# A change to a kernel

A Trainium2 kernel in raw Bass. Each change is traced through the code before it is run; then its result is given, and at the end why.

## The inputs

From the reference program:

~~~python
D_MODEL = 1024
BATCH = 1
SEQ = 1024
DEPTH = 1
DEC_BATCH = 8
DEC_SEQ = 1
PAST_LEN = 2048
PAGE_SIZE = 128
H_A = 4
HD_A = 64
G_B = 4
CHUNK_B = 128
W_B = 256
H_C = 4
HD_C = 64
DILATED_PAIRS = ((128, 1), (512, 4), (2048, 16))
WINDOW_C = 2048
N_BUCKETS = 32
MAX_DIST = 2048
POOL_WINDOWS = (2, 4, 8, 16)
G_D = 4
C_D = 64
POOL_BUF = 15
N_BRANCH = 4
MIX_W = 256
Q_BLOCK = 128
D_IN = 3 * H_A * HD_A + H_A + 2 * W_B + 3 * H_C * HD_C + G_D * C_D
N_EXPERTS = 16
N_GROUPS = 4
TOP_K = 2
D_EXPERT = 256
ALPHA = (2 * DEPTH) ** 0.25
BETA = (8 * DEPTH) ** -0.25
LN_EPS = 1e-5
NEG_INF = -1e30
kernel_name = 'hybrid_fox_gmlp_dilated_pool_moe_step'
~~~

The reference program's inputs, by name, type and shape:

~~~text
x_prompt: float32 [1, 1024, 1024]
x_sample: float32 [8, 1, 1024]
cache_k_a: float32 [1, 160, 128, 4, 64]
cache_v_a: float32 [1, 160, 128, 4, 64]
cache_logf_a: float32 [1, 160, 128, 4]
state_k_c: float32 [1, 8, 2048, 4, 64]
state_v_c: float32 [1, 8, 2048, 4, 64]
state_pool_d: float32 [1, 8, 15, 256]
page_table: int32 [8, 16]
w_in: float32 [1, 1024, 2308]
b_forget: float32 [1, 4]
sgu_ln_g: float32 [1, 256]
sgu_ln_b: float32 [1, 256]
w_spatial: float32 [1, 4, 128, 128]
b_spatial: float32 [1, 4, 128]
t5_table: float32 [32, 4]
w_pool: float32 [1, 4, 64, 64]
pool_scale: float32 [1, 256]
w_gate: float32 [1, 1024, 4096]
b_gate: float32 [1, 4, 1024]
w_branch: float32 [1, 4, 256, 1024]
w_out: float32 [1, 1024, 1024]
ln1_g: float32 [1, 1024]
ln1_b: float32 [1, 1024]
w_router: float32 [1024, 16]
b_router: float32 [16]
w1: float32 [1, 16, 1024, 256]
w3: float32 [1, 16, 1024, 256]
w2: float32 [1, 16, 256, 1024]
ln2_g: float32 [1, 1024]
ln2_b: float32 [1, 1024]
~~~

## The kernel

This version passes the check below. Parts that the changes do not touch are left out, as marked.

~~~python
import math
from contextlib import ExitStack
import numpy as np
import concourse.bass as bass
# ... lines 5 to 10 stand in the diff
ACT = mybir.ActivationFunctionType
AX = mybir.AxisListType
P = 128
D = 1024
KD = D // P
SEQ = 1024
NT = SEQ // P
NB = 8
TOK = SEQ + NB
CH = TOK // 3
PAST = 2048
PAGES = PAST // P
H = 4
HD = 64
W = 256
NE = 16
NG = 4
FE = 256
ALPHA = 2.0 ** 0.25
EPS = 1e-5
NEG = -1e30
SCALE = HD ** -0.5
WINDOWS = (2, 4, 8, 16)
DILATED = ((128, 1), (512, 4), (2048, 16))
NBUCK = 32
OVER = (2 * TOK - 2) // P
SLOTS = (NE + OVER) * P
TBW = SEQ + P
WM = D + W
CHUNKS = {"uv": (772, 512), "qka": (0, 512), "vfa": (512, 260), "qkc": (1284, 512), "vpd": (1796, 512)}
ORDER = ("uv", "vfa", "qka", "qkc", "vpd")
TILE_ORDER = (8, 0, 1, 2, 3, 4, 5, 6, 7)
RORDER = (8, 0, 1, 2, 3, 4, 5, 6, 7)
VFA_ORDER = (2, 3, 4, 5, 6, 7, 0, 1)
PROJECTED = ([("uv", t) for t in TILE_ORDER] + [("vfa", NT)] + [("vfa", t) for t in VFA_ORDER[:2]] + [("qka", NT)]
             + [("vfa", t) for t in VFA_ORDER[2:]]
             + [("qka", t) for t in TILE_ORDER[1:]] + [("qkc", NT), ("vpd", NT)]
             + [(c, t) for c in ("qkc", "vpd") for t in TILE_ORDER[1:]])
MERGED = (1, 3, 2, 0)
OUT_SLOT = {1: 0, 3: 1, 2: 2, 0: 3}
SC = {"qka": 0, "vfa": 512, "qkc": 772, "vpd": 1284}
SW = 1796
def rows(t):
    return P if t < NT else NB
def build(nc, a):
    ctx = ExitStack()
    with ctx:
        names = [0]
        BASE = 16512
        def at(off, shape, dt=F32):
            names[0] += 1
            return ctx.enter_context(placed(nc, f"b{names[0]}_{off}", shape, dt, BASE + off))
        sems = {}
        GOES_ON = {
            "hid": ("sc", 64), "h": ("sc_free", 64), "hs": ("ex", 64), "htr": ("pv", 16), "hT": ("evicted", 45),
            "xtr": ("proj", 45), "xh": ("pt0", 64), "xl": ("ks", 16), "w13h": ("kq", 8), "w13l": ("dv", 24),
            "w2h": ("sgd", 96), "w2l": ("wsplit", 64), "hl": ("mlo", 10), "dna": ("tb_mm", 2), "down": ("tb_src", 2), "ya": ("obT", 9), "yb": ("dT", 9),
            "fdma": ("lfg", 128), "selfd": ("lfg", 160), "kc": ("lfg", 192), "sinit": ("idx", 1), "self": ("wsp_m", 4), "selfs": ("tbl", 48),
            "vdma2": ("kdma0", 128), "vdma3": ("kdma1", 128), "vc0": ("lfg", 704), "vc1": ("vc1", 0),
            "plg": ("po_mm", 6), "lgT": ("oDn", 6), "sel16": ("fb", 1),
            "os": ("softplus", 2), "x2": ("v_done", 1), "vo": ("lpre", 1), "heads": ("ltot", 1),
        }
        def S(name):
            name = GOES_ON.get(name, (name, 0))[0]
            if name not in sems:
                sems[name] = ctx.enter_context(nc.semaphore(name))
            return sems[name]
        def N(name, count):
            return GOES_ON[name][1] + count
        TOKB = KD * TOK * 4
        XT, OT, MT, RING = 0, TOKB, 2 * TOKB, 3 * TOKB
        RINGB = TOKB + 8192
        QK = RING + RINGB
        VR = QK + 16384
        PD = VR + 8192
        BI = PD + 8192
        TMP = BI + 16384
        xT = at(XT, [P, KD, TOK])
        oT = at(OT, [P, 4, 2, TOK])
        mT = at(MT, [P, KD, TOK])
        w_ring = at(RING, [P, 2, KD, 512])
        uv = at(QK, [P, NT + 1, 512])
        qT = at(QK, [P, 2, SEQ])
        kT = at(QK + 8192, [P, 2, SEQ])
        va = at(VR, [P, NT, W])
        vp = at(VR, [P, NT, 512])
        fb = at(BI, [P, H, SEQ])
        tb = at(BI, [P, H, SEQ])
        gbB = at(BI, [P, 2, W])
        st_s = at(BI + 5120, [P, W])
        wsp = at(BI + 2048, [P, 4, P])
        trilB = at(BI + 4096, [P, P])
        s_nat = at(TMP, [P, SW])
        o = TMP + SW * 4
# ... lines 105 to 111 stand in the diff
        faz = at(o, [P, NT + 1, H]); o += 144
        fae = at(o, [P, NT + 1, H]); o += 144
        fal = at(o, [P, NT + 1, H]); o += 144
        lf = at(o, [P, NT + 1, H]); o += 144
        lpre = at(o, [P, H, NT]); o += 128
        st6 = at(o, [P, 2, 6]); o += 48
        mv = at(o, [P, NT + 1, 2]); o += 80
        rs = at(o, [P, NT + 1]); o += 48
        rs2 = at(o, [P, NT + 1]); o += 48
        swb = at(o, [P, 2, 4]); o += 32
        am = at(o, [P, 8]); o += 32
        asum = at(o, [P, 8]); o += 32
        arec = at(o, [P, 8]); o += 32
        lgb = at(o, [P, 32]); o += 128
        psc = at(o, [P, 2]); o += 16
        idx = at(o, [P, NB, 4], U32); o += 128
        bC = at(o, [P, 4, H]); o += 64
        sel = at(o, [P, H]); o += 16
        selfs = at(o, [P, 2, H]); o += 32
        mx = at(o, [P, 32]); o += 128
        mcol = at(o, [P, 1]); o += 16
        one = at(o, [P, 1]); o += 16
        mrow = at(o, [P, 32]); o += 128
        dsum = at(o, [P, 32]); o += 128
        drec = at(o, [P, 32]); o += 128
        ltot = at(o, [P, 32]); o += 128
        assert BASE + o <= 229368, BASE + o
        o = MT
        o += 8192
        lfg = at(o, [P, NB, 16, H]); o += 2048
        lfs = at(o, [P, 2, NB, 16, H]); o += 4096
        ptb = at(o, [P, NB], I32); o += 32
        ptk = at(o, [P, 4]); o += 16
        bNew = at(o, [P, 1]); o += 32
        trisA = at(o, [P, P]); o += 512
        tri_neg = at(o, [P, P]); o += 512
        ones_neg = at(o, [P, P]); o += 512
        fT = at(o, [P, P]); o += 512
        lfh = at(o, [P, H, NT]); o += 128
        assert o <= MT + 24576 and MT + 24576 + KD * 260 * 4 <= RING
        pA, pC = at(TMP, [P, NB * 17 * H + 32]), at(TMP + 2304, [P, NB * 4 * H + 32])
        sA = pA[:, 0:NB * 17 * H].rearrange("p (b r h) -> p b r h", b=NB, h=H)
        sC = pC[:, 0:NB * 4 * H].rearrange("p (b r h) -> p b r h", b=NB, h=H)
        decay = at(TMP + 2944, [P, NB, 16, H])
        v_new = at(TMP + 4992, [P, 2, W])
        assert 4992 + 2 * W * 4 <= SW * 4
        qA, qC, vo = at(NAT, [P, 2, W]), at(NAT + 2048, [P, W]), at(NAT + 3072, [P, W])
        OB = TOKB // 4
        def key_tile(s):
            return key_tiles[1 if s % 2 else 0 if s <= 8 else 2]
        key_tiles = [at(QK + n * OB, [P, 8, W]) for n in (2, 3, 0)]
        value_tiles = [at(o, [P, 8, W]) for o in (QK, OT + OB, QK + OB, OT + 3 * OB)]
        kc = at(RING + TOKB + 4 * WM, [P, 3, W])
        vc = [at(OT + OB + 4096 * u, [P, 3, W]) for u in range(2)]
        assert 4 * WM + 3 * W * 4 <= 8192
        halves = [at(PSB, [P, SEQ]), at(PSB + 4096, [P, SEQ])]
        pbuf = [halves + [at(OT + 2 * (TOKB // 4) + o, [P, SEQ]) for o in (0, 4096)],
                halves + [at(MT, [P, SEQ]), at(MT + 4096, [P, SEQ])]]
        pT_even, pT_odd = at(RING + TOKB, [P, NT, 2 * P]), at(PD, [P, NT, 2 * P])
        def pT_of(br, hh):
            return pT_even if hh == 0 else vp[:, :, W:2 * W] if br else pT_odd
        oh_rev = at(OT, [NBUCK + 1, TBW])
        tb_row = at(PSB, [P, TBW])
        oh_dec = at(OT + 23040, [NBUCK + 1, 4, P])
        t5 = at(OT + 25088, [NBUCK + 1, H])
        bands = at(PSB, [P, 4, 3, P])
        wpb = at(PSB + 6144, [P, 2, P])
        dT = at(RING, [P, 2, TOK])
        sd = at(PSB + 7168, [P, W])
        spool = at(RING + 16384, [P, 16, W])
        ps = ctx.enter_context(nc.psum_tensor("ps", [P, 8, 512], F32))
        def pj_index(chunk, t):
            return PROJECTED.index((chunk, t))
        VFA_DONE = pj_index("vfa", VFA_ORDER[-1]) + 1
        W_FREE = {2: 9, 3: VFA_DONE, 4: 27}
        wS = [[at(RING + TOKB, [P, 4, 512], F32R), at(PSB, [P, 4, 512], F32R)],
              [at(OT + 3 * (TOKB // 4), [P, 4, 512], F32R), at(OT + 2 * (TOKB // 4), [P, 4, 512], F32R)]]
        w_low = [at(RING + 16384 * u, [P, KD, 512], F32R) for u in range(2)]
# ... lines 190 to 273 left out
        for nm, shape, dt in (("before", [P, P], F32), ("ones2", [P, P], F32), ("valid", [P, 9], F32), ("tileno", [P, OVER], F32),
                              ("brow", [P, 16], F32), ("first", [P, 16], F32), ("base", [P, 16], F32), ("token", [P, 9], F32)):
            rt[nm] = at(o, shape, dt)
            o += 4 * int(np.prod(shape[1:]))
# ... lines 278 to 291 left out
        for nm, shape, dt in (("gsc", [P, 9, 4], F32), ("gin", [P, 9, 4], F32), ("gsum", [P, 9], F32), ("grec", [P, 9], F32), ("g0", [P, 9], F32), ("top", [P, 9], F32),
# ... lines 293 to 296 left out
            o += 4 * int(np.prod(shape[1:]))
# ... lines 298 to 312 left out
        def emit_sp2(sp):
# ... lines 314 to 329 left out
            for nm in ("before", "valid", "tileno", "first", "base", "token"):
# ... lines 331 to 435 left out
        def emit_pe2(pe, mm, tr):
            def mm3(out, hi, lo, mhi, mlo, start, stop):
                mm(out, hi, mhi, start=start, stop=False)
                mm(out, hi, mlo, start=False, stop=False)
                return mm(out, lo, mhi, start=False, stop=stop)
# ... lines 441 to 447 left out
            def spread(n):
                pe.wait_ge(S("dmc"), n)
                mm(ps[:, 4, P:P + 32], mcol[0:32, 0:1].to_broadcast([32, P]), ident[0:32, 0:32],
                   start=True, stop=True).then_inc(S("dmb"), 1)
            def total(n):
                pe.wait_ge(S("dsum"), n)
                mm(ps[:, 4, 2 * P:2 * P + 32], one[:, 0:1].to_broadcast([P, P]), dsum[:], start=True, stop=True).then_inc(S("dtot"), 1)
            def values_of_c(b):
# ... lines 456 to 459 left out
                for r in range(4):
                    w = (b * 4 + r) * H
                    m = mm(ps[32 * r:32 * r + 32, 5 + b % 2, 0:W], pC[:, w:w + 32], vc[b % 2][:, r, :] if r < 3 else v_new[:, b % 2, :],
                           start=True, stop=True)
                m.then_inc(S("dv"), 1)
            def values_a(s):
# ... lines 466 to 471 left out
                for r in range(8 + half):
                    a_, g = half * 8 + r, r % 4
                    w = (b * 17 + a_) * H
                    m = mm(ps[32 * g:32 * g + 32, 5 + b % 2, 0:W], pA[:, w:w + 32], value_tiles[s % 4][:, r, :] if r < 8 else v_new[:, b % 2, :],
                           start=(a_ < 4), stop=(a_ >= 13))
                m.then_inc(S("dv"), 1)
            def heads_out(first, b):
# ... lines 479 to 481 left out
                for f in range(2):
                    m = mm(ps[:, 7, 384 + 2 * (NB * f + b):386 + 2 * (NB * f + b)], vo[:, f * P:(f + 1) * P], sel[:, 2 * f:2 * f + 2],
# ... lines 484 to 554 left out
            def part_logits(s):
# ... lines 556 to 559 left out
                for k in range(KD):
                    g = k % 4
                    m = mm(ps[32 * g:32 * g + 32, part_bank(s), 384:384 + r], wr[:, k, :], x1T[:, k, 0:r],
                           start=(k < 4), stop=(k >= 4))
                m.then_inc(S("plg"), 1)
            def logits(s):
# ... lines 566 to 571 left out
                mm(ps[0:r, 6 + batch_of(s) % 2, s * NE:(s + 1) * NE], lgT[:, 0:r], sel16[:], start=True, stop=True
                   ).then_inc(S("lg"), 1)
            def positions(b):
# ... lines 575 to 578 left out
                mm(ps[:, 6 + b % 2, 144:144 + w], rt["before"][:], m_, start=True, stop=True)
                mm(ps[:, 6 + b % 2, 256:256 + w], rt["ones2"][:], m_, start=True, stop=True).then_inc(S("pos"), 1)
# ... lines 581 to 829 left out
        def emit_dve2(dve, link, out_high, last_item):
# ... lines 831 to 987 left out
            dve.tensor_reduce(sel16[:], ident[:].rearrange("p (g j) -> p j g", g=4)[:, 0:NE, :], AX.X, ALU.add).then_inc(S("sel16"), 1)
# ... lines 989 to 1143 left out
                dve.tensor_scalar(rt["to"][:, q % 8:q % 8 + 1], xg[:, u, D + 3:D + 4], 0.0 if e < NE else rt["unused"][:, e - NE:e - NE + 1],
                                  4096.0, ALU.add, ALU.add)
# ... lines 1146 to 1178 left out
            overflow()
            far_slots()
            w13_low(2)
            rows_low(0)
            rows_low(1)
            w13_low(3)
            w2_low(0)
            times(0)
            h_low(0)
            for q in range(NQ):
                if q + 2 < NQ:
                    w13_low(2 * q + 4)
                if q + 1 < NQ:
                    times(q + 1)
                if q + 2 < NQ:
                    rows_low(q + 2)
                    w13_low(2 * q + 5)
                if q + 1 < NQ:
                    w2_low(q + 1)
                    h_low(q + 1)
            def finish(s):
                r = rows(WORDER[s])
                z = acc[0:r, s, 0:D]
                f = fs[0:r, s % 4]
                dve.wait_ge(S("sd"), NT + 1 + s + 2)
                link(dve.reciprocal(f[:, 4:5], f[:, 3:4]))
                dve.wait_ge(S("ln2"), 32)
                link(dve.scalar_tensor_tensor(z, z, f[:, 1:2], ln2[0:r, 0, :], ALU.add, ALU.mult))
                dve.scalar_tensor_tensor(z, z, f[:, 4:5], ln2[0:r, 1, :], ALU.mult, ALU.add).then_inc(S("y_ready"), 1)
            for s in range(NT + 1):
                finish(s)
        def emit_pool2(pool):
            def scatter(slots, s, c, bound, sem):
                r = rows(WORDER[s])
                pool.indirect_dma_start(a["xs"], bass.IndirectOffsetOnAxis(rt[slots][0:r, s, c:c + 1], 0), acc[0:r, s, :], None,
                                        bounds_check=bound, oob_is_err=False).then_inc(S(sem), 16)
            pool.wait_ge(S("xs0"), CLEARED)
            for b, (s0, s1) in enumerate(BATCHES):
                pool.wait_ge(S("near"), b + 1)
                pool.wait_ge(S("x1"), s1)
                for s in range(s0, s1):
                    for c in range(2):
                        scatter("slotS", s, c, NE * P - 1, "scat")
            def add_rows(q):
                u = q % 2
                if q:
                    pool.wait_ge(S(f"ys{1 - u}"), 16 * ((q - 1) // 2 + 1))
                pool.wait_ge(S("ya"), N("ya", q + 1))
                pool.wait_ge(S("yb"), N("yb", q + 1))
                pool.indirect_dma_start(a["yd"], bass.IndirectOffsetOnAxis(rt["to"][:, q % 8:q % 8 + 1], 0), yo[q % 4][:], None,
                                        bounds_check=TOK - 1, oob_is_err=False, compute_op=ALU.add).then_inc(S(f"ys{u}"), 16)
            pool.wait_ge(S("far"), 1)
            for s in range(NT + 1):
                for c in range(2):
                    scatter("slotO", s, c, SLOTS - 1, "scat_far")
            pool.wait_ge(S("xd"), 16 * (NT + 1))
            for q in range(NQ):
                add_rows(q)
        block = ctx.enter_context(nc.Block())
        @block.sync
        def _(sp):
            sp.dma_start(ident[:], a["ident"]).then_inc(S("ident"), 16)
            def load_w(n):
                c0, cw = CHUNKS[ORDER[n]]
                if n >= 2:
                    sp.wait_ge(S("proj"), W_FREE[n])
                for kh in range(2):
                    sp.dma_start(w_ring[:, n % 2, kh * 4:kh * 4 + 4, 0:cw],
                                 a["w_in"][:, kh * 4:kh * 4 + 4, c0:c0 + cw]).then_inc(S(f"w{n % 2}"), 16)
            sp.dma_start(xT[:, :, SEQ:TOK], a["xT"][:, :, SEQ:TOK]).then_inc(S("xs"), 16)
            load_w(0)
            for q in range(4):
                sp.dma_start(xT[:, :, q * 256:q * 256 + 256],
                             a["xT"][:, :, q * 256:q * 256 + 256]).then_inc(S(f"xq{q}"), 16)
            load_w(1)
            sp.dma_start(t5[0:NBUCK, :], a["t5_table"]).then_inc(S("tbl"), 16)
            sp.dma_start(oh_rev[:], a["oh_rev"]).then_inc(S("tbl"), 16)
            sp.dma_start(oh_dec[:], a["oh_dec"]).then_inc(S("tbl"), 16)
# ... lines 1257 to 1263 stand in the diff
            sp.dma_start(trilB[:], a["tril_T"]).then_inc(S("cst"), 16)
            sp.dma_start(bsp[:], a["b_spatial"]).then_inc(S("cst"), 16)
            sp.dma_start(swb[0:NB, 0, :], a["w_spatial_00"].to_broadcast([NB, 4])).then_inc(S("cst"), 16)
            sp.dma_start(swb[0:NB, 1, :], a["b_spatial_0"].to_broadcast([NB, 4])).then_inc(S("cst"), 16)
            sp.dma_start(bNew[:], a["new_mask"]).then_inc(S("cst"), 16)
            sp.dma_start(ptk[:], a["row_group"]).then_inc(S("cst"), 16)
            sp.dma_start(psc[:], a["pool_scale"]).then_inc(S("cst"), 16)
            for b in range(NB):
                sp.dma_start(ptb[:, b:b + 1], a["page_rep"][b].rearrange("(p o) -> p o", o=1)).then_inc(S("cst"), 16)
            load_w(2)
            sp.wait_ge(S("tb_src"), 1)
            sp.dma_start(a["tb_dram"].rearrange("h (r i u) -> (h r) i u", i=H, u=TBW),
                         tb_row[:].rearrange("r (o u) -> r o u", o=1).to_broadcast([P, H, TBW])).then_inc(S("tb_out"), 16)
            def store_nat(chunk, kcol, out, src_out):
                for t in TILE_ORDER[1:]:
                    sp.wait_ge(S("evicted"), pj_index(chunk, t) + 1)
                    sp.dma_start(a[out][t * P:(t + 1) * P, :],
                                 nat[:, t % 2, kcol:kcol + W]).then_inc(S(f"st{t % 2}"), 16)
            def sample_out(chunk, pieces):
                c0, cw = SC[chunk], CHUNKS[chunk][1]
                sp.wait_ge(S("evicted"), pj_index(chunk, NT) + 1)
                sp.dma_start(a["s_dram"][:, c0:c0 + cw], s_nat[0:NB, c0:c0 + cw]).then_inc(S(f"sd_{chunk}"), 16)
                for out, lo in pieces:
                    sp.dma_start(a[out], s_nat[0:NB, lo:lo + W]).then_inc(S("out"), 16)
            def self_scores(br):
                sp.wait_ge(S("self"), N("self", br + 1))
                sp.dma_start(a["self_dram"][br:br + 1, :].rearrange("o (b h) -> (o b) h", h=H), selfs[0:NB, br, :]).then_inc(S("selfs"), 16)
            sp.wait_ge(S("v_done"), 1)
            sp.dma_start(a["vb_s"], uv[0:NB, NT, W:2 * W]).then_inc(S("out_vb"), 16)
            sample_out("vfa", [("v_a_s", 512)])
            sample_out("qka", [("k_a_s", 256)])
            self_scores(0)
            load_w(3)
            sp.wait_ge(S("evicted"), VFA_DONE)
            sp.dma_start(a["v_a_p"].rearrange("(t p) w -> p t w", p=P), va[:]).then_inc(S("out_va"), 16)
            sp.wait_ge(S("lf"), 1)
            sp.dma_start(a["lf_p"].rearrange("(t p) h -> p t h", p=P), lf[:, 0:NT, :]).then_inc(S("out_lf"), 16)
            sp.dma_start(a["lf_s"], lf[0:NB, NT, :]).then_inc(S("out_lf"), 16)
            sp.wait_ge(S("out_lf"), 32)
            sp.dma_start(lgb[:], a["lf_s"].rearrange("b h -> (b h)").rearrange("(o n) -> o n", o=1)
                         .to_broadcast([P, 32])).then_inc(S("lgb"), 16)
            store_nat("qka", W, "k_a_p", None)
            load_w(4)
            sample_out("qkc", [("k_c_s", 1028)])
            sp.wait_ge(S("tb_out"), 16)
            sp.wait_ge(S("pt_free0"), 32)
            sp.wait_ge(S("pt_free1"), 16)
            sp.dma_start(bands[:], a["bands"]).then_inc(S("bands"), 16)
            sp.wait_ge(S("wpb0"), 1)
            for g in range(4):
                lo = 64 * (g % 2)
                sp.dma_start(wpb[lo:lo + 64, g // 2, lo:lo + 64], a["w_pool"][g]).then_inc(S("bands"), 16)
            self_scores(1)
            store_nat("qkc", W, "k_c_p", None)
            sample_out("vpd", [("v_c_s", 1284), ("pd_s", 1540)])
            sp.wait_ge(S("proj"), 37)
            sp.dma_start(spool[0:NB, 0:15, :], a["state_pool"]).then_inc(S("spool"), 16)
            sp.dma_start(spool[0:NB, 15, :], s_nat[0:NB, 1540:1796]).then_inc(S("spool"), 16)
            sp.wait_ge(S("evicted"), pj_index("vpd", NT - 1) + 1)
            sp.dma_start(a["pool_p"], vp[P - 15:P, NT - 1, W:2 * W]).then_inc(S("out_pool"), 16)
            for h in range(H):
                src = a["tb_dram"][h, P - 1:P - 1 + P * (TBW - 1)].rearrange("(p u) -> p u", u=TBW - 1)[:, 0:SEQ]
                sp.dma_start(tb[:, h, :], src).then_inc(S("tb_in"), 16)
            sp.dma_start(a["v_c_p"].rearrange("(t p) w -> p t w", p=P), vp[:, :, 0:W]).then_inc(S("out_vc"), 16)
            emit_sp2(sp)
        @block.tensor
        def _(pe):
            mm = nc.tensor.matmul
            def tr(out, in_, n=P):
                return nc.tensor.transpose(out, in_, ident[0:n, 0:n])
            def project(chunk, t):
                n = ORDER.index(chunk)
                cw = CHUNKS[chunk][1]
                j = pj_index(chunk, t)
                pe.wait_ge(S(f"w{n % 2}"), 32 * (n // 2 + 1))
                if n == 0:
                    pe.wait_ge(S("xs") if t == NT else S(f"xq{t // 2}"), 16)
# ... lines 1341 to 1343 left out
                for k in range(KD):
                    if t == NT:
                        for g in range(4):
                            c = slice(g * cw // 4, (g + 1) * cw // 4)
                            m = mm(ps[32 * g:32 * g + NB, j % 2, 0:cw // 4], xT[:, k, SEQ:TOK], w_ring[:, n % 2, k, c],
                                   start=(k == 0), stop=(k == KD - 1))
                    else:
# ... lines 1351 to 1355 left out
                        mm(ps[:, j % 2, 0:cw], hi, whi, start=(k == 0), stop=False)
                        mm(ps[:, j % 2, 0:cw], hi, wlo, start=False, stop=False)
                        m = mm(ps[:, j % 2, 0:cw], lo, whi, start=False, stop=(k == KD - 1))
# ... lines 1359 to 1366 left out
            for n, (lo, hi) in enumerate(TB_PARTS):
                for h in range(H):
                    m = mm(ps[32 * h:32 * h + 32, 5 + n, 0:hi - lo], t5[:, h:h + 1].to_broadcast([NBUCK + 1, 32]), oh_rev[:, lo:hi],
                           start=True, stop=True)
            m.then_inc(S("tb_mm"), 1)
            for i in range(4):
                m = mm(ps[:, 4, i * H:(i + 1) * H], oh_dec[:, i, :], t5[:], start=True, stop=True)
            m.then_inc(S("tb_mm"), 1)
            def spatial(g):
                if g == 0:
                    pe.wait_ge(S("wsp_m"), 4)
                    pe.wait_ge(S("v_done"), 1)
                    pe.wait_ge(S("tb_src"), 1)
                elif g >= 2:
                    pe.wait_ge(S("ob"), g)
                mm(ps[:, 6 + g % 2, :].rearrange("p (t c) -> p t c", t=NT), wsp[:, g, :],
                   uv[:, 0:NT, W + 64 * g:W + 64 * g + 64], start=True, stop=True).then_inc(S("band_mm"), 1)
            def ob_transposes(*tiles):
                for t in tiles:
                    if t == 0:
                        pe.wait_ge(S("ob"), 5)
                        pe.wait_ge(S("tb_src"), 2)
                    if t >= 2:
                        pe.wait_ge(S("obT"), t - 1)
                    r = rows(t)
                    for f in range(2):
                        m = tr(ps[:, 4 + t % 2, f * P:f * P + r], uv[0:r, t, f * P:(f + 1) * P], r)
                    m.then_inc(S("ob_tr"), 1)
            project("vfa", VFA_ORDER[0])
            project("vfa", VFA_ORDER[1])
            project("qka", NT)
            spatial(0)
            spatial(1)
            project("vfa", VFA_ORDER[2])
            spatial(2)
            spatial(3)
            project("vfa", VFA_ORDER[3])
            ob_transposes(0, 1)
            project("vfa", VFA_ORDER[4])
            ob_transposes(2, 3)
            project("vfa", VFA_ORDER[5])
            ob_transposes(4, 5)
            project("vfa", VFA_ORDER[6])
            ob_transposes(6, 7, 8)
            project("vfa", VFA_ORDER[7])
            def qk_transposes(chunk, t, base):
                i = TILE_ORDER.index(t)
                pe.wait_ge(S("evicted"), pj_index(chunk, t) + 1)
                if i >= 3:
                    pe.wait_ge(S(f"qkT_{chunk}"), i - 2)
                elif chunk == "qka":
                    pe.wait_ge(S("obT"), NT + 1)
                else:
                    pe.wait_ge(S("pt_free0"), 32)
                    pe.wait_ge(S("pt_free1"), 16)
                    pe.wait_ge(S("on"), 8)
                for f in range(4):
                    m = tr(ps[:, 4 + t % 2, f * P:(f + 1) * P], nat[:, t % 2, f * P:(f + 1) * P])
                m.then_inc(S(f"qk_tr_{chunk}"), 1)
            def forget():
                pe.wait_ge(S("lpre"), 1)
                mm(ps[0:32, 3, 0:P], lfh[:].rearrange("p h t -> p (h t)"), tri_neg[:], start=True, stop=False)
                mm(ps[0:32, 3, 0:P], lpre[:].rearrange("p h t -> p (h t)"), ones_neg[:], start=False, stop=True).then_inc(S("fb_mm"), 1)
            for i, t in enumerate(TILE_ORDER):
                if i:
                    project("qka", t)
                if i >= 2:
                    qk_transposes("qka", TILE_ORDER[i - 1], 0)
                if i == 4:
                    forget()
            qk_transposes("qka", 7, 0)
            project("qkc", NT)
            def attention(br, bias_ready, v_of, tail):
                pt_used = [32 * br, 16 * br]
                def scores(u):
                    qt, hp = UNITS[u]
                    L = P * (qt + 1)
                    if u:
                        pe.wait_ge(S("sc_free"), 32 * br + (2 * u if qt >= 4 else 2 * (u - 1)))
                    for c in range(0, L, 512):
                        e = min(L, c + 512)
                        for hh in range(2):
                            lo = 64 * hh
                            bank = 2 * hh + (c // 512 if qt >= 4 else u % 2)
                            m = mm(ps[:, bank, 0:e - c], qT[lo:lo + 64, hp, qt * P:(qt + 1) * P], kT[lo:lo + 64, hp, c:e],
                                   start=True, stop=br == 1 or e < L)
                            if br == 1 and e == L:
                                m.then_inc(S("sc"), 1)
                    if br == 0:
# ... lines 1456 to 1462 stand in the diff
                    pe.wait_ge(S("ex"), 32 * br + n + 1)
                    for c in range(1 + (qt >= 4)):
                        if c == 1:
                            pe.wait_ge(S("pt_free1"), 16 * br + 2 * WIDE[u] + hh)
                        elif n:
                            pe.wait_ge(S("pt_free0"), 32 * br + n - 1)
                        bank = 5 if c else (4, 7)[hh]
                        for k in range(4 * c, min(qt + 1, 4 * c + 4)):
                            m = tr(ps[:, bank, (k % 4) * P:(k % 4 + 1) * P], pbuf[br][n % 4][:, k * P:(k + 1) * P])
                        m.then_inc(S(f"pt{c}"), 1)
                def values(i):
                    j, hp = PAIRS[i]
                    pe.wait_ge(S("rec"), 8 * br + i + 1)
                    pe.wait_ge(S("on"), 8 * br + i)
                    for a_ in range(2):
                        for hh in range(2):
                            col = 4 * (i % 2) + 2 * a_ + hh
                            mm(ps[64 * hh:64 * hh + 64, 6, W + a_ * P:W + (a_ + 1) * P], arec[:, col:col + 1].to_broadcast([P, 64]), ident[:],
                               start=True, stop=True)
                    pe.wait_ge(S("pt_free0"), 32 * br + 4 * (i + 1))
                    if j >= 2:
                        pe.wait_ge(S("pt_free1"), 16 * br + 2 * WIDE[2 * i + 2])
                    for k in range(2 * j + 2):
                        lo = 0 if k <= 2 * j else P
                        for hh in range(2):
                            m = mm(ps[64 * hh:64 * hh + 64, 6, lo:2 * P], v_of(k, 2 * hp + hh), pT_of(br, hh)[:, k, lo:2 * P],
                                   start=(k == 0), stop=(k == 2 * j + 1))
                    m.then_inc(S("pv"), 1)
                bias_ready()
                scores(0)
                for u in range(16):
                    if u < 15:
                        scores(u + 1)
                    if u % 2 == 0 and u:
                        values(u // 2 - 1)
                    transposes(u, 0)
                    transposes(u, 1)
                tail()
                values(7)
            def bias_a():
                pe.wait_ge(S("evicted"), 28)
                pe.wait_ge(S("qkT_qka"), 8)
                pe.wait_ge(S("ltot"), 1)
                mm(ps[:, 5, 0:32], trisA[:], ltot[:], start=True, stop=True).then_inc(S("lsuf"), 1)
            def tail_a():
                pe.wait_ge(S("sc_free"), 32)
                project("vpd", NT)
            attention(0, bias_a, lambda k, h: va[:, k, h * 64:h * 64 + 64], tail_a)
            for i, t in enumerate(TILE_ORDER):
                if i:
                    project("qkc", t)
                if i >= 2:
                    qk_transposes("qkc", TILE_ORDER[i - 1], 0)
            qk_transposes("qkc", 7, 0)
            for i, t in enumerate(TILE_ORDER):
                if i:
                    project("vpd", t)
            pe.wait_ge(S("bands"), 80)
            pe.wait_ge(S("evicted"), 45)
            for g in range(4):
                if g >= 2:
                    pe.wait_ge(S("dn"), g - 1)
                col = slice(W + 64 * g, W + 64 * g + 64)
                pg = ps[:, g % 2, :].rearrange("p (t c) -> p t c", t=NT)
                mm(pg[:, 1:NT, :], bands[:, g, 1, :], vp[:, 1:NT, col], start=True, stop=False)
                mm(pg[:, 1:NT, :], bands[:, g, 2, :], vp[:, 0:NT - 1, col], start=False, stop=True)
                mm(pg[:, 0, :], bands[:, g, 0, :], vp[:, 0, col], start=True, stop=True).then_inc(S("band_mm"), 1)
            pe.wait_ge(S("dn"), 5)
            for t in range(NT + 1):
                if t >= 2:
                    pe.wait_ge(S("dT"), t - 1)
                else:
                    pe.wait_ge(S("qkT_qkc"), 8)
                r = rows(t)
                src = vp[:, t, W:2 * W] if t < NT else sd[0:NB, :]
                for f in range(2):
                    m = tr(ps[:, 4 + t % 2, f * P:f * P + r], src[:, f * P:(f + 1) * P], r)
                m.then_inc(S("d_tr"), 1)
            pe.wait_ge(S("dT"), NT + 1)
            for f in range(2):
                for c in range(3):
# ... lines 1544 to 1546 left out
                    mm(ps[:, n % 2, 0:CH], wpb[:, f, :], dT[:, f, c * CH:(c + 1) * CH],
# ... lines 1548 to 1552 left out
            emit_pe2(pe, mm, tr)
# ... lines 1554 to 1724 left out
        def _(dve):
# ... lines 1726 to 1751 left out
            dve.wait_ge(S("cst"), 16 * 22)
# ... lines 1753 to 1817 left out
            link(dve.tensor_reduce(sel[:], ident[:].rearrange("p (g j) -> p j g", g=4)[:, 0:H, :], AX.X, ALU.add))
# ... lines 1819 to 1864 left out
            def attention(br, bias_of, side):
                def shifted(u, hh):
# ... lines 1867 to 1871 left out
                    dve.wait_ge(S("sc"), 32 * br + n + 1)
# ... lines 1873 to 1875 left out
                    bank = 2 * hh if qt >= 4 else 2 * hh + u % 2
                    src = ps[:, bank:bank + 1 + (qt >= 4), :].rearrange("p a b -> p (a b)")[:, 0:L]
# ... lines 1878 to 1961 left out
            def side_c(u):
                if u == 10:
# ... lines 1964 to 1969 left out
                    dve.memset(sA[:, :, 16, :], NEG)
# ... lines 1971 to 2017 left out
                b, half = s // 2, s % 2
                if s >= 4:
                    pool.wait_ge(S("dv"), NB + s - 3)
                gather(value_tiles[s % 4][:].rearrange("p r w -> p (r w)"), a["cache_v"], idx[:, b, half:half + 1], f"vdma{s % 4}")
                if half:
                    pool.dma_start(v_new[0:1, b % 2, :], a["s_dram"][b:b + 1, 512:512 + W]).then_inc(S(f"vdma{s % 4}"), 16)
            def split_x(k, n):
                pool.tensor_copy(xH[:, k, :], xT[:, k, :]).then_inc(S("x2"), 1)
                pool.wait_ge(S("x2"), N("x2", 2 * n + 1))
                pool.tensor_tensor(xL[:, k, :], xT[:, k, :], xH[:, k, :].bitcast(F32), ALU.subtract).then_inc(S("x2"), 1)
            pool.wait_ge(S("proj"), 45)
            split_x(2, 0)
            pool.wait_ge(S("dn"), 1)
            for k in range(3, KD):
                split_x(k, k - 2)
            pool.wait_ge(S("oD"), 1)
            split_x(0, KD - 2)
            split_x(1, KD - 1)
            pool.wait_ge(S("pv"), 16)
            pool.memset(zeros[:], 0.0).then_inc(S("zeroed"), 1)
            pool.wait_ge(S("sc_free"), 64)
            pool.wait_ge(S("out_vc"), 16)
            pool.wait_ge(S("sinit"), N("sinit", 1))
            pool.wait_ge(S("selfs"), N("selfs", 32))
            for br, to in ((0, sA[0:1, :, 16, :]), (1, sC[0:1, :, 3, :])):
                pool.dma_start(to, a["self_dram"][br:br + 1, :].rearrange("o (b h) -> o b h", h=H)).then_inc(S("selfd"), 16)
            for nm in ("sd_vfa", "sd_qka", "sd_qkc", "sd_vpd"):
                pool.wait_ge(S(nm), 16)
            load_q(0)
            load_q(1)
            load_keys(0)
            load_keys(1)
            load_keys_c(0)
            for s in range(2, 9):
                load_keys(s)
                if s % 2:
                    load_q(s // 2 + 1)
                load_keys_c(s - 1)
            load_keys(9)
            load_q(5)
            load_keys(10)
            load_values_c(0)
            load_values_c(1)
            load_keys(11)
            load_q(6)
            load_keys(12)
            load_values_c(2)
            load_keys(13)
            load_q(7)
            for b in range(3, 6):
                load_values_c(b)
            load_keys(14)
            load_values_c(6)
            load_values_c(7)
            load_keys(15)
            pool.wait_ge(S("dv"), NB)
            load_values(1)
            pool.wait_ge(S("ks"), 15)
            load_values(0)
            pool.wait_ge(S("mb"), 48)
            pool.wait_ge(S("ks"), 2 * NB)
            for s in range(2, 2 * NB):
                load_values(s)
            emit_pool2(pool)
def placed(nc, name, shape, dt, offset):
    class _C:
        def __enter__(self):
            return nc.alloc_sbuf_tensor_at(name, shape, dt, offset=offset, align_bytes=16)
        def __exit__(self, *_):
            return False
    return _C()
def buckets(dist):
    exact, longest = NBUCK // 2, 2048
    d = np.maximum(dist, 1).astype(np.float32)
    large = exact + (np.log(d / exact) / np.log(longest / exact) * (NBUCK - exact)).astype(np.int32)
    large = np.minimum(large, NBUCK - 1)
    return np.where(dist < exact, dist, large).astype(np.int32)
def constants():
# ... lines 2096 to 2102 stand in the diff
        n = sum(0 <= d <= w and d % s == 0 for w, s in DILATED)
        if n:
            rev[buckets(np.array(d)), u] = 1
        rev[NBUCK, u] = math.log(n) if n else NEG
    dec = np.zeros((NBUCK + 1, 4, P), f)
    for n, (w, s) in enumerate(DILATED):
        dec[buckets(w - s * np.arange(P)), n, np.arange(P)] = 1
    dec[0, 3, 0] = 1
    dec[NBUCK, 3, 0] = math.log(len(DILATED))
    dec[NBUCK, 3, 1:] = NEG
    bands = np.zeros((P, 4, 3, P), f)
    for g, w in enumerate(WINDOWS):
        near = (j <= i) & (j > i - w)
        bands[:, g, 0] = np.where(near, 1 / np.minimum(w, i + 1), 0) - (i == j)
        bands[:, g, 1] = np.where(near, 1 / w, 0) - (i == j)
        bands[:, g, 2] = np.where(j - P > i - w, 1 / w, 0)
    p = np.arange(P)
    c |= {"oh_rev": rev, "oh_dec": dec, "bands": bands, "new_mask": np.where(p == 0, 0, NEG).astype(f)[:, None],
          "row_group": np.stack([p % 8 * 2, p % 8 * 2 + 1, p % 8, p * 0], 1).astype(f),
          "valid": np.concatenate([(p < NB)[:, None], np.ones((P, NT))], 1).astype(f),
          "tileno": np.tile(np.arange(OVER, dtype=f), (P, 1)), "first": np.tile(np.arange(NE, 0, -1, dtype=f), (P, 1)),
          "base": np.tile(P * np.arange(NE, dtype=f), (P, 1)),
          "token": (np.array(RORDER)[None, :] * P + p[:, None] - 4096).astype(f)}
    return c
def split_k(w):
    return w.reshape(-1, P, w.shape[-1]).transpose(1, 0, 2)
OUTS = {"y_p": (SEQ, D), "y_s": (NB, D), "k_a_p": (SEQ, W), "v_a_p": (SEQ, W), "lf_p": (SEQ, H), "k_a_s": (NB, W),
        "v_a_s": (NB, W), "lf_s": (NB, H), "k_c_p": (SEQ, W), "v_c_p": (SEQ, W), "k_c_s": (NB, W), "v_c_s": (NB, W),
        "pool_p": (15, W), "pd_s": (NB, W), "vb_s": (NB, W)}
SHAPES = {"y_p": (1, SEQ, D), "y_s": (NB, 1, D), "k_a_p": (1, 1, NT, P, H, HD), "v_a_p": (1, 1, NT, P, H, HD),
          "lf_p": (1, 1, NT, P, H), "k_a_s": (1, NB, 1, H, HD), "v_a_s": (1, NB, 1, H, HD), "lf_s": (1, NB, 1, H),
          "k_c_p": (1, 1, SEQ, H, HD), "v_c_p": (1, 1, SEQ, H, HD), "k_c_s": (1, NB, 1, H, HD),
          "v_c_s": (1, NB, 1, H, HD), "pool_p": (1, 1, 15, W), "pd_s": (1, NB, 1, W), "vb_s": (1, NB, 1, W)}
SCRATCH = {"f_dram": ((H, SEQ), F32), "s_dram": ((NB, SW), F32), "self_dram": ((2, NB * H), F32), "tb_dram": ((H, P * TBW), F32), "xs": ((SLOTS, D + 4), F32),
           "yd": ((TOK, D), F32)}
def lay_out(v):
    v = {k: np.asarray(x) for k, x in v.items()}
    x = np.concatenate([v["x_prompt"].reshape(SEQ, D), v["x_sample"].reshape(NB, D)])
    n_pool = v["cache_k_a"].shape[1]
    wg = v["w_gate"][0].reshape(KD, P, 4, KD, P).transpose(2, 3, 1, 0, 4).reshape(4, KD, P, -1)
    bg = v["b_gate"][0].reshape(4, KD, P)[..., None]
    wb = v["w_branch"][0].reshape(4, 2, P, KD, P).transpose(0, 3, 2, 1, 4).reshape(4, KD, P, -1)
    w13 = np.concatenate([v[n][0].reshape(NE, KD, P, FE).transpose(0, 2, 1, 3) for n in ("w1", "w3")], -1)
    arrays = {
        "x": x, "xT": split_k(np.ascontiguousarray(x.T)), "w_in": split_k(v["w_in"][0]),
        "w_merge": np.concatenate([wg, wb, bg], -1)[list(MERGED)].reshape(4 * KD, P, WM + 1), "w_out": split_k(v["w_out"][0]), "w_router": np.pad(split_k(v["w_router"]), ((0, 0), (0, 0), (0, 32 - NE))),
        "w13": w13.reshape(NE, P, -1), "w2": v["w2"][0].reshape(NE, 2, P, D).transpose(0, 2, 1, 3).reshape(NE, P, -1),
        "pool_scale": v["pool_scale"][0].reshape(2, P).T, "w_pool": v["w_pool"][0],
        "w_spatial": v["w_spatial"][0].transpose(2, 0, 1), "b_spatial": v["b_spatial"][0].T,
        "w_spatial_00": v["w_spatial"][0][:, 0, 0][None], "b_spatial_0": v["b_spatial"][0][:, 0][None],
        "b_forget": v["b_forget"], "sgu_ln_g": v["sgu_ln_g"], "sgu_ln_b": v["sgu_ln_b"], "t5_table": v["t5_table"],
        "ln1_g": v["ln1_g"], "ln1_b": v["ln1_b"], "ln2_g": v["ln2_g"], "ln2_b": v["ln2_b"],
        "b_router": v["b_router"][None], "cache_k": v["cache_k_a"].reshape(n_pool * 16, -1),
        "cache_v": v["cache_v_a"].reshape(n_pool * 16, -1), "cache_lf": v["cache_logf_a"].reshape(n_pool * 8, -1),
        "state_k": v["state_k_c"].reshape(NB, PAST, W), "state_v": v["state_v_c"].reshape(NB, PAST, W),
        "state_pool": v["state_pool_d"][0], "page_rep": np.repeat(v["page_table"], 8, axis=1),
    }
    return {k: np.ascontiguousarray(x) for k, x in (arrays | constants()).items()}
def kernel(**inputs):
    from concourse import bacc
    from concourse.bass_utils import run_bass_kernel_spmd
    nc = bacc.Bacc("TRN2", target_bir_lowering=False, num_devices=1)
    arrays = lay_out(inputs)
    a = {k: nc.dram_tensor(f"in_{k}", x.shape, mybir.dt.from_np(x.dtype), kind="ExternalInput").ap()
         for k, x in arrays.items()}
    for k, shape in OUTS.items():
        a[k] = nc.dram_tensor(f"out_{k}", shape, F32, kind="ExternalOutput").ap()
    for k, (shape, dt) in SCRATCH.items():
        a[k] = nc.dram_tensor(f"tmp_{k}", shape, dt, kind="Internal").ap()
    build(nc, a)
    got = run_bass_kernel_spmd(nc, [{f"in_{k}": x for k, x in arrays.items()}], core_ids=[0]).results[0]
    return tuple(got[f"out_{k}"].reshape(SHAPES[k]) for k in OUTS)
~~~

## The check

Each version is built for the chip and then run in the instruction-level simulator with its race detector on. The run must end, and the outputs must be finite and agree with the reference within bounds. A version can fail by a data race, a semaphore race, a deadlock, NaN or inf, wrong values, a read of memory that it has not written, or a refusal by the build. The simulator fills memory that was never written with NaN and refuses most reads of bytes that still belong to an earlier tile.

## Change 1, to the kernel above

~~~diff
--- before.py
+++ after.py
@@ -5,6 +5,8 @@
 from concourse import mybir
 F32 = mybir.dt.float32
 F32R = mybir.dt.float32r
+BF16 = mybir.dt.bfloat16
+U16 = mybir.dt.uint16
 I32 = mybir.dt.int32
 U32 = mybir.dt.uint32
 ALU = mybir.AluOpType
@@ -105,7 +107,7 @@
         ident = at(o, [P, P]); o += 512
         nat = at(o, [P, 2, 512]); NAT = o; o += 4096
         PSB = o; o += 8192
-        causal = at(o, [P, P]); o += 512
+        causal_bits, causal = at(o, [P, 2, P], U16), at(o, [P, 2, P], BF16); o += 512
         bsp = at(o, [P, 4]); o += 16
         bfb = at(o, [P, H]); o += 16
         fa = at(o, [P, NT + 1, H]); o += 144
@@ -1257,7 +1259,7 @@
             sp.dma_start(bfb[:], a["b_forget"].to_broadcast([P, H])).then_inc(S("cst"), 16)
             sp.dma_start(tri_neg[:], a["tri_neg"]).then_inc(S("cst"), 16)
             sp.dma_start(trisA[:], a["tri_after"]).then_inc(S("cst"), 16)
-            sp.dma_start(causal[:], a["causal"]).then_inc(S("cst"), 16)
+            sp.dma_start(causal_bits[:], a["causal"]).then_inc(S("cst"), 16)
             sp.dma_start(gbB[:, 0, :], a["sgu_ln_g"].to_broadcast([P, W])).then_inc(S("cst"), 16)
             sp.dma_start(gbB[:, 1, :], a["sgu_ln_b"].to_broadcast([P, W])).then_inc(S("cst"), 16)
             sp.dma_start(wsp[:], a["w_spatial"]).then_inc(S("cst"), 16)
@@ -1456,7 +1458,7 @@
                         for hh in range(2):
                             bank = 2 * hh + ((L - 1) // 512 if qt >= 4 else u % 2)
                             w = (L - P) % 512
-                            mm(ps[:, bank, w:w + P], ident[:], causal[:], start=False, stop=True).then_inc(S("sc"), 1)
+                            mm(ps[:, bank, w:w + P], causal[:, 0, :], causal[:, 1, :], start=False, stop=True).then_inc(S("sc"), 1)
                 def transposes(u, hh):
                     qt, hp = UNITS[u]
                     n = 2 * u + hh
@@ -2096,7 +2098,7 @@
     f = np.float32
     i, j = np.arange(P)[None, :], np.arange(P)[:, None]
     c = {"ident": np.eye(P, dtype=f), "tri_neg": -(j <= i).astype(f), "tri_after": (j > i).astype(f),
-         "tril_T": (j <= i).astype(f), "causal": np.where(i <= j, 0, NEG).astype(f), "before": (j < i).astype(f)}
+         "tril_T": (j <= i).astype(f), "causal": np.stack([i == j, np.where(i <= j, 0, -2.0 ** 100)], 1).astype(f).view(np.uint16)[..., 1::2], "before": (j < i).astype(f)}
     rev = np.zeros((NBUCK + 1, TBW), f)
     for u in range(TBW):
         d = SEQ - 1 - u
~~~

### Trace

1. The diff, hunk by hunk.
- Two dtype names, `BF16` and `U16`, are added.
- `causal` changes from F32 `[P, P]` to two placements at one offset: `causal_bits` U16 `[P, 2, P]` and `causal` BF16 `[P, 2, P]`, with `o += 512`.
- The load writes `causal_bits[:]`, still adding 16 to `cst`.
- The mask matmul in `scores` takes `causal[:, 0, :]` and `causal[:, 1, :]` in place of `ident[:]` and `causal[:]`. It touches PSUM banks 0 to 3 and semaphore `sc`.
- The host array `causal` becomes a uint16 array built from an identity and a mask.

2. Placement. Old size is 128 * 4 = 512 bytes; new size is 2 * 128 * 2 = 512 bytes per partition. Both `at` calls are evaluated before `o += 512`, so both get the same offset. `names[0]` advances in each call, so the names differ. Neither `bsp` nor anything later moves, and the space total is unchanged. The offset remains a legal start for 2-byte elements.

3. Host array. `i` is `[1, 128]` and `j` is `[128, 1]`, so `i == j` and the `where` are both `[128, 128]`. Stacking on axis 1 gives `[128, 2, 128]`; `astype(f)` makes float32. `.view(np.uint16)` doubles the last axis to 256, and `[..., 1::2]` keeps 128 high halves on a little-endian host. Does truncation lose value? 1.0 is 0x3F800000, and -2^100 has an all-zero mantissa, so both low halves are zero and bf16 holds each exactly. Zero is 0x0000. A value of -1e30 would have been rounded; -2^100, about -1.27e30, is not. `lay_out` makes the strided result contiguous, and the DRAM tensor takes uint16 from the array.

4. Load. Source and destination are both uint16 `[128, 2, 128]`, so there is no cast. That matters because the Trainium skill's DMA page allows a cast only from GpSimd, while this DMA is on `sp`. Row 0 writes 256 elements, all 512 bytes. The outer dimension is 128.

5. Semaphore total. Is `16 * 22` on `cst` still right? The DMAs are bfb, tri_neg, trisA, causal, gbB twice, wsp, trilB, bsp, swb twice, bNew, ptk and psc, which is 14, plus 8 for `ptb`: 22. The total is 352, as DVE waits.

6. Does PE see the bytes before reading them under the other name? `bias_a` runs before `scores(0)` and has `pe.wait_ge(S("ltot"), 1)`; the DVE side has `dve.wait_ge(S("cst"), 16 * 22)`. The `ltot` producer is in lines left out, so its position after that wait is not visible. However, the diff removes no wait, and the byte range and writer are the same as before. PE's possible LDWEIGHTS pull-ahead now concerns `causal[:, 0, :]`, which is loaded once and rewritten by no printed line. Aliasing of two placed tensors is by address: `qT` and `uv` share QK in the same way, with ordering from semaphores.

7. Operand legality. Both operands are bf16, 128 partitions, 128 stationary and 128 moving columns at unit step. Output is fp32 PSUM, 128 columns inside one bank. Mixed groups: the first matmul is fp32 with `start=True`, and the second is bf16 with `start=False`. The PSUM page makes accumulation depend on `has_written` bits and fp32 words, not on operand dtype, so the mask adds onto the scores.

8. Trips. For u with qt = 0, L = 128: w = 0, bank `2 * hh + u % 2`, and `e == L` gives `stop=False` before the mask. For qt = 4, L = 640: the second chunk covers 512 to 640 in bank `2 * hh + 1`, and the mask has (640 - 1) // 512 = 1, w = 0. For qt = 7, L = 1024: bank `2 * hh + 1`, w = 384, ending at column 512. Each trip still gives one `sc` increment per hh, so `sc` counts hold. PE matmuls finish in program order, so the increment on the bf16 matmul covers the fp32 one before it.

9. Value. The product is identity.T @ mask, so row j, column i gets 0 for i <= j and -2^100 otherwise. Is the orientation changed? The old mask was `np.where(i <= j, 0, NEG)`: the same. Each kept element adds 1 * 0 and no rounding of scores, which remain in fp32. In each row the diagonal stays, so the row maximum is a real score and masked exponentials become 0. -1.27e30 is far from the fp32 limit, also after adding a bias of ordinary size. Zero times -2^100 is -0 or 0, never NaN.

10. Other users of `causal`. No printed line uses it besides the load and this matmul; the left-out lines cannot be judged.

11. Weighing. No fault was met. The riskiest access is the bf16 read of bytes written under the U16 name; the unchanged offset, the full 512-byte write and the retained `cst` load with its wait chain close it as far as printed lines show. The forecast is that the version passes, with a small residual risk in a builder rule on bf16 operands.

Verdict before the run: it passes the check (chance of passing: 88 in 100).

### Result

The version read memory that it had not written, or went out of bounds.

~~~text
RuntimeError: Attempt to read data for sbuf tensor b20_209424_68 (id: 25) accessed memory that's potentially conflicting with
  - b19_209424_67 (line 2087, 
~~~

## Trying a fix

The message refuses a read of `b20_209424_68` because its bytes conflict with `b19_209424_67`; the text is cut after the reference to line 2087. From TMP at 189440, adding 7184 for `s_nat`, 512 for `ident`, 4096 for `nat` and 8192 for PSB gives 209424. Counting the `at` calls makes `causal_bits` number 19 and `causal` number 20. The DMA writes the bytes as b19, and the mask matmul reads them as b20, which nothing wrote. The changed placement line set this off. Sharing as `uv` and `qT` do is different: each is filled under its own name. A repair needs one tensor for load and read, with bf16 as a view of it. Making the view at the placement leaves the load and matmul lines as they are. No other printed placement pair repeats this slip.

~~~diff
--- before.py
+++ after.py
@@ -108,5 +108,6 @@
         nat = at(o, [P, 2, 512]); NAT = o; o += 4096
         PSB = o; o += 8192
-        causal_bits, causal = at(o, [P, 2, P], U16), at(o, [P, 2, P], BF16); o += 512
+        causal_bits = at(o, [P, 2, P], U16); o += 512
+        causal = causal_bits[:].bitcast(BF16)
         bsp = at(o, [P, 4]); o += 16
         bfb = at(o, [P, H]); o += 16
~~~

The matmul now reads the tensor that the DMA wrote, so the conflict between two names is gone. The view keeps 2-byte elements, shape and offset, and the space total and `cst` count do not move. `bitcast` is already used on `xH`. The remaining risk is a rule hidden behind the first fault, such as a bf16 matmul that ends a group begun in fp32, or slicing a view; both look acceptable, so a pass is likely. Chance of passing: 91 in 100.

The patched version passed the check.

The run confirms that one tensor with a bf16 view passes, including the fp32 group that ends in a bf16 matmul; the patched version was not run on a chip. The view changes no address, byte, instruction or order, so it quiets the check while the program does the same, and it gives up nothing of the change. That `uv` and `qT` are "each filled under its own name" rests partly on left-out lines.

## Why change 1 failed

The deciding rule comes from the message and the stated check: most reads under one tensor's name are refused where the bytes were last written under another's. Before the change, `causal` was one tensor, loaded and read under that name.

The patch satisfies the checker and cures no data fault. The SBUF page of the Trainium skill describes an operand as a start address with steps and a dtype, with no tensor name, so a chip would read the same bytes.

The trace in hindsight. Step 6 went wrong. It asked whether PE sees the bytes "under the other name", then closed with: "Aliasing of two placed tensors is by address: `qT` and `uv` share QK in the same way". It assumed that ordering by semaphore suffices. Sharing a region in order to reuse it, where each tenant is filled before it is read, differs from filling one tensor in order to read another. The check refuses most "reads of bytes that still belong to an earlier tile", and the diff gives tensor `causal` no write at all.

The printed code also shows the idiom for another dtype: `xH[:, k, :].bitcast(F32)` reinterprets the same tensor and places no second one. Step 11 repeats the error when it lets the "full 512-byte write" and the wait chain close the read.

Steps 2, 3, 5, 8 and 9, on placement size, host array, the `cst` total of 22 loads, mask trips and orientation, hold, and the patched version keeps what they describe. The passing run also bears out step 7, where a bf16 matmul adds onto an fp32 group.

To carry over. When a change places a second tensor at the same offset to reinterpret dtype, look for a write under the name that is read; without one this simulator refuses most reads, however well the accesses are ordered. A `bitcast` of the tensor that was written avoids the second owner.
